# A change to a kernel

A Trainium2 kernel in Tile. Each change is traced through the code before it is run; then its result is given, and at the end why.

## The inputs

From the reference program:

~~~python
D_MODEL = 1024
BATCH = 1
SEQ = 1024
DEPTH = 1
D_MIX = D_MODEL
ATTN_HEADS = 8
ATTN_KV_HEADS = 2
ATTN_HEAD_DIM = 64
ATTN_GROUP = ATTN_HEADS // ATTN_KV_HEADS
WINDOW = 128
BLOCK = 128
N_BUCKETS = 32
MAX_DISTANCE = 128
GDN_HEADS = 4
GDN_HEAD_DIM = 128
CONV_K = 5
CHUNK = 64
N_DIR = 2
D_FF = 4 * D_MODEL
EPS = 1e-6
ATTN_Q = ATTN_HEADS * ATTN_HEAD_DIM
ATTN_KV = ATTN_KV_HEADS * ATTN_HEAD_DIM
GDN_W = GDN_HEADS * GDN_HEAD_DIM
D_IN = ATTN_Q + 2 * ATTN_KV + 4 * GDN_W + 2 * N_DIR * GDN_HEADS
SPLIT_POINTS = (ATTN_Q,
                ATTN_Q + ATTN_KV,
                ATTN_Q + 2 * ATTN_KV,
                ATTN_Q + 2 * ATTN_KV + 3 * GDN_W,
                ATTN_Q + 2 * ATTN_KV + 4 * GDN_W,
                ATTN_Q + 2 * ATTN_KV + 4 * GDN_W + N_DIR * GDN_HEADS)
N_BRANCH = 3
BRANCH_WIDTH = D_MODEL // 2
POOL_WINDOWS = (2, 4, 8, 16)
N_POOL_GROUPS = len(POOL_WINDOWS)
POOL_GROUP = BRANCH_WIDTH // N_POOL_GROUPS
CONV_K_2 = 3
SB_HEAD_DIM = 64
def setup_inputs(seed=0):
    out = dict(first_inputs(seed))
    for name, value in second_inputs(seed + 1).items():
        if name != "x":
            out[name + "_2"] = value
    return out
def setup_inputs(seed=0):
    import zlib
    import numpy as np
    out = dict(_drawn_inputs(seed))
    spreads = {}
    factors = {'norm_mix_w': 2.724,
     'attn_sink': 64.0,
     'gdn_norm_w': 4.465,
     'conv_b_2': 8.0,
     'norm_ffn_w': 8.0}
    for name, (base, spread) in spreads.items():
        noise = np.random.default_rng([zlib.crc32(name.encode()), seed]).standard_normal(out[name].shape)
        drawn = base * np.exp(spread * noise) if base else spread * noise
        out[name] = __import__('jax').numpy.asarray(drawn.astype(out[name].dtype))
    for name, factor in factors.items():
        out[name] = (out[name] * factor).astype(out[name].dtype)
    return out
~~~

## The kernel

This version passes the check below. Parts that the changes do not touch are left out, as marked.

~~~python
from contextlib import ExitStack
import numpy as np
import concourse.bass as bass
import concourse.tile as tile
from concourse import mybir
from concourse._compat import with_exitstack
F32 = mybir.dt.float32
F32R = mybir.dt.float32r
AF = mybir.ActivationFunctionType
ALU = mybir.AluOpType
AX = mybir.AxisListType
PSUM = bass.MemoryType.PSUM
DRAM = bass.MemoryType.DRAM
P = 128
T = 1024
NEG = -1e30
EPS = 1e-6
_BACK = [0, 1, 2, 3, 4, 5, 6, 7, 8, 8, 8, 8] + [9] * 4 + [10] * 7 + [11] * 9 + [12] * 14 + [13] * 18 + [14] * 27 + [15] * 38
def _bucket(rel):
    return _BACK[abs(rel)] + (16 if rel > 0 else 0)
def _constants():
    i = np.arange(P)
    row, col = i[:, None], i[None, :]
    up = (row <= col).astype(np.float32)
# ... lines 25 to 35 left out
    for u in range(512):
        r = u - 255
        if abs(r) <= 128:
            rel[_bucket(r), u] = 1.0
        else:
            rel[32:, u] = NEG
    return {"cst": np.ascontiguousarray(cst), "rel": rel}
@with_exitstack
def tile_hybrid_layers(ctx, tc, a, out):
    nc = tc.nc
    act, dve, gp, pe, sp = nc.scalar, nc.vector, nc.gpsimd, nc.tensor, nc.sync
    dma = sp.dma_start
    put = act.dma_start
    def pool(c, name, bufs=1, **k):
        k.setdefault("reuse_waits", "tile")
        return c.enter_context(tc.tile_pool(name=name, bufs=bufs, **k))
    act.preload_act_table_set("natural_log_exp_and_others")
    cp = pool(ctx, "const")
    sm = pool(ctx, "small", 4)
    wp = pool(ctx, "weights")
    tp = pool(ctx, "tmp", 4)
    pmc = ctx.enter_context(ExitStack())
    pm = [pool(pmc, "pmm", 2, space=PSUM)]
    dr = pool(ctx, "dram", 1, space=DRAM)
    def scratch(name, shape):
        return dr.tile(shape, F32, name=name, tag=name)
    def tmp(tag="t", bufs=3):
        return tp.tile([P, 512], F32, name=tag, tag=tag, bufs=bufs)
    def f32(x):
        return x.bitcast(F32)
    ident = cp.tile([P, P], F32, name="ident")
    dma(ident, a["cst"][:, 0:P])
    cc = cp.tile([P, 4], F32, name="cc")
    dve.memset(cc[:, 0:1], 1.0)
    dve.memset(cc[:, 1:2], 1.28e-10)
    dve.memset(cc[:, 2:3], -0.5)
    dve.memset(cc[:, 3:4], 0.5)
    one, c_gdn, mhalf, phalf = (cc[:, j : j + 1] for j in range(4))
    junk = cp.tile([P, 512], F32, name="junk")
    def split(H, L, src, eng=None):
        act.copy(H, src)
        (eng or dve).tensor_sub(L, src, f32(H))
    busy = [False]
    def weight(src, n=1):
        raw = wp.tile([P, 512], F32, name="raw", tag="raw", bufs=3)
        dma(raw.rearrange("p (k m) -> p k m", k=n), src.rearrange("(k p) m -> p k m", p=P))
        H, L = (wp.tile([P, 512], F32R, name=f"w{q}", tag=f"w{q}", bufs=8) for q in "hl")
        if busy[0]:
            dve.tensor_copy(H, raw)
            gp.tensor_sub(L, raw, f32(H))
        else:
            split(H, L, raw, gp)
        return H, L
    def rows(W, k, c0):
        return weight(W[k * P : (k + 1) * P, c0 : c0 + 512])
    def cols(W, c0, n, K=8):
        g = [weight(W[k * P : (k + n) * P, c0 : c0 + 512 // n], n) for k in range(0, K, n)]
        def tile_of(k, m):
            c = (k % n) * (512 // n) + m * P
            return tuple(x[:, c : c + P] for x in g[k // n])
        return tile_of
    def dense(*args, **kw):
        for _ in dense_parts(*args, **kw):
            pass
    def dense_parts(W, c0, n, acts, epi, K=8, by_half=False):
        g = cols(W, c0, n, K)
        M = 4 // n
        for m, h in [(m, h) for h in range(2) for m in range(M)] if by_half else [(m, h) for m in range(M) for h in range(2)]:
            ps = acc512()
            for k in range(K):
                mm3(ps, g(k, m), acts[k][h], k == 0, k == K - 1)
                if k < K - 1:
                    yield
            epi(m, h, ps)
            yield
    def mm3(ps, A, B, first, last, asl=slice(None), bsl=slice(None)):
        pe.matmul(ps, A[0][:, asl], B[0][:, bsl], start=first, stop=False)
        pe.matmul(ps, A[0][:, asl], B[1][:, bsl], start=False, stop=False)
        pe.matmul(ps, A[1][:, asl], B[0][:, bsl], start=False, stop=last)
    def acc512():
        return pm[0].tile([P, 512], F32, name="mm", tag="mm")
    def sigmoid(s, x):
        act.activation(s, x, AF.Exp, scale=-1.0)
        dve.tensor_scalar(s, s, 1e18, 1.0, op0=ALU.min, op1=ALU.add)
        act.activation(s, s, AF.Ln)
        act.activation(s, s, AF.Exp, scale=-1.0)
    def rstd_of(halves):
        st = sm.tile([P, 8], F32, name="st", tag="st")
        for j in range(2):
            act.activation(junk, halves[j], AF.Square, accum_out=st[:, j : j + 1])
        return rstd_from(st)
    def rstd_from(sums):
        st = sm.tile([P, 8], F32, name="st2", tag="st2")
        dve.tensor_add(st[:, 2:3], sums[:, 0:1], sums[:, 1:2])
        dve.tensor_scalar(st[:, 3:4], st[:, 2:3], 1.0 / T, EPS, op0=ALU.mult, op1=ALU.add)
        gp.tensor_tensor(st[:, 4:5], st[:, 3:4], mhalf, op=ALU.pow)
        return st[:, 4:5]
    def to_units(halves, rs, i, wb, U, banks):
        cs = slice((i % 4) * P, (i % 4) * P + P)
        for j in range(2):
            xs = tmp()
            dve.scalar_tensor_tensor(xs, halves[j], rs, wb[:, 512 * j : 512 * j + 512], op0=ALU.mult, op1=ALU.mult)
            ps = banks[j]
            for q in range(4):
                pe.transpose(ps[:, q * P : q * P + P], xs[:, q * P : q * P + P], ident)
            H, L = (u[:, :, cs] for u in U[i // 4][j])
            pq = ps.rearrange("p (k t) -> p k t", k=4)
            act.copy(H, pq)
            dve.tensor_sub(L, pq, f32(H))
    def units(pl, name):
        return [[(pl.tile([P, 4, 512], F32R, name=f"{name}h", tag=name), pl.tile([P, 4, 512], F32R, name=f"{name}l", tag=name))
                 for _ in range(2)] for _ in range(2)]
    def kts(U, n=8):
        return [[tuple(u[:, k % 4, :] for u in U[h][k // 4]) for h in range(2)] for k in range(n)]
# ... lines 150 to 158 left out
    xbq_d = [[scratch(f"{n}{d}_d", [8, 4, P, P]) for d in range(2)] for n in ("inv", "key", "qry")]
    rb = ctx.enter_context(ExitStack())
    mk = pool(rb, "masks")
    gates = pool(rb, "gates")
    masks = mk.tile([P, 5, P], F32, name="masks")
# ... lines 164 to 166 left out
    G = {n: gates.tile([P, 2, 8, 4], F32, name=f"G{n}", tag=f"G{n}") for n in
         ("gc", "gl", "beta", "eg", "ed", "el", "br")}
    NR = gates.tile([P, 8, 4], F32, name="NR")
    R2 = gates.tile([P, 8, 4], F32, name="R2")
    SS = gates.tile([P, 8, 4], F32, name="SS")
    bc = gates.tile([P, 24], F32, name="bc")
    cw = gates.tile([P, 5, 12], F32, name="cw")
    gnw = gates.tile([P, 1], F32, name="gnw")
    pb = ctx.enter_context(ExitStack())
    pg = pool(pb, "pg", 2, space=PSUM)
    def bank():
        return pg.tile([P, 512], F32, name="g", tag="g")
    def bank2():
        return pg.tile([P, 512], F32, name="g2", tag="g2", bufs=2)
    halves = pg.tile([P, 2, 4, 64], F32, name="gi", tag="gi", bufs=1)
    def bank3():
        return pg.tile([P, 512], F32, name="g3", tag="g3", bufs=1)
    vap = pool(rb, "va")
    VA = vap.tile([P, 8, 2, 2, 64], F32R, name="VA")
    AB = vap.tile([P, 8, 16], F32, name="AB")
    sx = ctx.enter_context(ExitStack())
    xp = pool(sx, "xn", 8, side="right")
    s1 = ctx.enter_context(ExitStack())
    cvp = pool(s1, "cv", 4)
    ip = pool(s1, "inv", 1)
    up = pool(s1, "up", 2)
    def up_tile(tag, n=1, bufs=None):
        bufs = bufs or 2
        t = up.tile([P, n, 512], F32, name=tag, tag=tag, bufs=bufs)
        return t[:, 0, :] if n == 1 else t
    XU = units(xp, "xn")
    XN = kts(XU)
    wb = ip.tile([P, T], F32, name="wb", tag="U", bufs=2)
    for i in range(8):
        hx = cvp.tile([P, T + 4], F32, name="cv", tag="cv")[:, :T].rearrange("p (j c) -> p j c", j=2) if 0 < i < 5 else up_tile("e", 2)
# ... lines 202 to 207 left out
    def conv_epi(seg, dst):
        def epi(m, h, ps):
            if h == 0:
                cv = cvp.tile([P, T + 4], F32, name="cv", tag="cv")
# ... lines 212 to 218 left out
            for hh in range(2):
# ... lines 220 to 222 left out
                if seg == 1:
                    act.activation(acc, cv[:, o : o + 512], AF.Copy, scale=cw[:, 0, c : c + 1])
                else:
                    dve.tensor_scalar(acc, cv[:, o : o + 512], cw[:, 0, c : c + 1], None, op0=ALU.mult)
                for t in range(1, 5):
# ... lines 228 to 233 left out
    def q_epi(m, h, ps):
        t = tmp()
        act.activation(t, ps, AF.Copy, scale=0.125)
        put(qa_d[m * P : (m + 1) * P, h * 512 : (h + 1) * 512], t)
    def k_epi(m, h, ps):
        t = up_tile("tq")
        act.copy(t, ps)
        put(ka_d[:, h * 512 : (h + 1) * 512], t)
    def kv_epi(m, h, ps):
# ... lines 243 to 250 left out
        H, L = (VA[:, 4 * h : 4 * h + 4, :, s, :] for s in range(2))
# ... lines 252 to 254 left out
    def ab_epi(m, h, ps):
        t = up_tile("tq")
        act.copy(t[:32], ps[:32])
        pt = bank()
        for q in range(4):
            pe.transpose(pt[:, q * 32 : q * 32 + 32], t[:32, q * P : q * P + P], ident[:32, :32])
        ab = pt[:, :P].rearrange("p (i s c) -> p i s c", i=4, s=2)
        act.copy(AB[:, 4 * h : 4 * h + 4, :], ab[:, :, 0])
        dve.tensor_add(AB[:, 4 * h : 4 * h + 4, :], AB[:, 4 * h : 4 * h + 4, :], ab[:, :, 1])
    raw = wp.tile([P, 512], F32, name="raw", tag="raw", bufs=3)
    dma(raw[:, 0:P].rearrange("p (k m) -> p k m", k=8), W1[:, 2816:2832].rearrange("(k p) m -> p k m", p=P))
    WAB = wp.tile([P, 512], F32R, name="wh", tag="wh", bufs=8)[:, 0 : 2 * P].rearrange("p (k s m) -> p k s m", k=8, s=2)
    split(WAB[:, :, 0], WAB[:, :, 1], raw[:, 0:P].rearrange("p (k m) -> p k m", k=8), gp)
    cr = tmp()
    dma(cr[:60, 0:P], a["conv_w"][0].rearrange("t (j p) -> (t j) p", p=P))
    ps = bank()
    pe.transpose(ps[:, 0:60], cr[:60, 0:P], ident[:60, :60])
    dve.tensor_copy(cw, ps[:, 0:60].rearrange("p (t j) -> p t j", t=5))
    dma(masks, a["cst"][:, P : 6 * P].rearrange("p (m c) -> p m c", c=P))
# ... lines 274 to 277 left out
    for h in range(2):
# ... lines 279 to 282 left out
        ab_epi(0, h, ps)
    def project(c0, epi):
        for j in range(2):
            dense(W1, c0 + 256 * j, 2, XN, lambda m, h, ps, j=j: epi(2 * j + m, h, ps))
    A8 = AB[:, :, 0:8].rearrange("p c (d h) -> p d c h", d=2)
    B8 = AB[:, :, 8:16].rearrange("p c (d h) -> p d c h", d=2)
    def b24(c):
        return bc[:, c : c + 8].rearrange("p (d o h) -> p d o h", d=2, o=1).to_broadcast([P, 2, 8, 4])
# ... lines 291 to 303 left out
    for d in range(2):
        pe.matmul(ps[:, 32 * d : 32 * d + 32], tri[d], w1[:, d].rearrange("p c h -> p (c h)"), start=True, stop=True)
    pe.matmul(ps[:, 64:128], ones, w1.rearrange("p d c h -> p (d c h)"), start=True, stop=True)
    flat = {n: G[n].rearrange("p d c h -> p (d c h)") for n in G}
    dve.tensor_copy(flat["gc"], ps[:, 0:64])
# ... lines 309 to 321 left out
    def chunk_of(src, c, tag):
        t = up_tile(tag)
        dma(t.rearrange("p (h c) -> p h c", h=4), src[:, :, c * P : (c + 1) * P].rearrange("h p c -> p h c"))
        return t
    def hs(h):
        return slice(h * P, (h + 1) * P)
    def by_head(x):
        return x.rearrange("p (h c) -> p h c", h=4)
# ... lines 330 to 340 left out
    z4 = ip.tile([P, P], F32, name="z4")
# ... lines 342 to 344 left out
    for c in range(8):
# ... lines 346 to 360 left out
        for h in range(4):
            pe.matmul(kk[:, hs(h)], kT[:, hs(h)], kT[:, hs(h)], start=True, stop=True)
        e = up_tile("e", 2)
        dma(e, e_d[c].rearrange("d i j -> i d j"))
# ... lines 365 to 370 left out
    for d in range(2):
        U = ip.tile([P, 32, 32], F32, name="U", tag="U", bufs=2)
        X = ip.tile([P, 32, 32], F32, name="X", tag="X", bufs=2)
        M = ip.tile([P, 31, 31], F32, name="M", tag="M", bufs=2)
# ... lines 375 to 380 left out
        for s in range(1, 32):
            i = 31 - s if d == 0 else s
            r = slice(i + 1, 32) if d == 0 else slice(0, i)
            m = M.rearrange("p a b -> p (a b)")[:, : s * s].rearrange("p (a b) -> p a b", a=s)
            (gp if d else dve).tensor_tensor(m, U[:, i, r].unsqueeze(1).to_broadcast([P, s, s]),
                                             X[:, r, r].rearrange("p j c -> p c j"), op=ALU.mult)
            dve.tensor_reduce(X[:, i, r], m, axis=AX.X, op=ALU.add)
        for b in range(4):
            r = slice(32 * b, 32 * b + 32)
            dma(xbq_d[0][d].rearrange("c h i j -> (c h) i j")[:, r, r], X[r])
    dense(W1, 512, 2, XN, kv_epi, by_half=True)
    rbt = tmp()
    dma(rbt[:32, 0:8], a["rel_bias"])
    oh = tmp()
    dma(oh[:32], a["rel"][0:32])
    ps = bank()
    pe.matmul(ps[:8, :], rbt[:32, 0:8], oh[:32], start=True, stop=True)
    ml = tmp()
    dma(ml[:8], a["rel"][32:40])
# ... lines 400 to 402 left out
    def z_epi(m, h, ps):
        t = tmp()
        act.copy(t, ps)
        put(zs_d[m * P : (m + 1) * P, h * 512 : (h + 1) * 512], t)
    PV, PQ, PZ, PA = (1792, conv_epi(2, gv_d)), (768, conv_epi(0, gq_d)), (2304, z_epi), (0, q_epi)
# ... lines 408 to 418 left out
    for c in (0, 7, 1, 6, 2, 5, 3, 4):
        kT, qT = chunk_of(gk_d, c, "kT"), chunk_of(gq_d, c, "qT")
        ps = bank2()
        for h in range(4):
            pe.matmul(ps[:, hs(h)], kT[:, hs(h)], qT[:, hs(h)], start=True, stop=True)
        e = up_tile("e", 2)
        dma(e, e_d[c].rearrange("d i j -> i d j"))
        for d in range(2):
# ... lines 427 to 429 left out
            put(xbq_d[2][d][c].rearrange("h i j -> i h j"), by_head(e[:, d]))
    s1.close()
    s2 = ctx.enter_context(ExitStack())
    xb = pool(s2, "xb", 3)
    ut = pool(s2, "ut", 6)
# ... lines 435 to 437 left out
    def ldt(tag="l1", bufs=None):
        return ld.tile([P, 512], F32, name=tag, tag=tag, bufs=bufs)
    def utt():
        return ut.tile([P, 512], F32, name="ut", tag="ut")
    def scaled(eng, o, x, g):
        eng.tensor_tensor(o.rearrange("p (h c) -> p h c", h=4), x.rearrange("p (h c) -> p h c", h=4),
                          g.unsqueeze(2).to_broadcast([P, 4, P]), op=ALU.mult)
    state = [None, None]
    OC = {}
    def chunk(step, d):
        return step if d == 0 else 7 - step
    inv = {}
    def invert(step, d):
        c = chunk(step, d)
        Xt, Bt = (xb.tile([P, 512], F32, name=n, tag=n, bufs=b) for n, b in (("X", XB), ("B", 3)))
        for n, t in enumerate((Xt, Bt)):
            dma(by_head(t), xbq_d[n][d][c].rearrange("h i j -> i h j"))
        X, B = by_head(Xt), by_head(Bt)
# ... lines 456 to 458 left out
        def blocks(x, n, q):
            return x.rearrange("p h (r q c) -> p h r q c", q=2, c=n)[:, :, :, q]
# ... lines 461 to 486 left out
        for h in range(4):
            pe.matmul(p2[:, h], Qs[:, h], X[:, h, rb], start=True, stop=True)
        dve.tensor_sub(X[ra, :, rb], X[ra, :, rb], p2[ra])
        inv[step, d] = X
    def advance(step, d):
        c = chunk(step, d)
        X = inv.pop((step, d))
        KQt = ldt("KQ", KV)
        KQ = by_head(KQt)
        dma(KQ, xbq_d[2][d][c].rearrange("h i j -> i h j"))
        kv = ld.tile([P, 2, 512], F32, name="kv", tag="kv", bufs=KV)
        dma(kv, kv_d[c].rearrange("n i j -> i n j"))
        k, v = kv[:, 0, :], kv[:, 1, :]
        S = state[d]
# ... lines 501 to 503 left out
        if S is not None:
# ... lines 505 to 511 left out
            for h in range(4):
                pe.matmul(ps[:, hs(h)], kT[:, hs(h)], S[:, hs(h)], start=True, stop=True)
            for h in range(4):
                dve.scalar_tensor_tensor(v[:, hs(h)], ps[:, hs(h)], G["eg"][:, d, c, h : h + 1], v[:, hs(h)],
# ... lines 516 to 518 left out
        for h in range(4):
            pe.matmul(ps[:, hs(h)], X[:, h], v[:, hs(h)], start=True, stop=True)
        vr = utt()
        act.copy(vr, ps)
        yield
        if step < 7:
            ps = bank2()
            for h in range(4):
                pe.matmul(ps[:, hs(h)], k[:, hs(h)], vr[:, hs(h)], start=True, stop=True)
            S2 = stp.tile([P, 512], F32, name="S", tag="S")
            if S is None:
                dve.tensor_copy(S2, ps)
            else:
                for h in range(4):
                    dve.scalar_tensor_tensor(S2[:, hs(h)], S[:, hs(h)], G["el"][:, d, c, h : h + 1], ps[:, hs(h)],
                                             op0=ALU.mult, op1=ALU.add)
            state[d] = S2
        yield
        ps = bank2()
        for h in range(4):
            if S is not None:
                pe.matmul(ps[:, hs(h)], S[:, hs(h)], qT[:, hs(h)], start=True, stop=False)
            pe.matmul(ps[:, hs(h)], vr[:, hs(h)], KQ[:, h], start=S is None, stop=True)
        if c not in OC:
            OC[c] = op.tile([P, 512], F32, name="oc", tag="oc")
            act.copy(OC[c], ps)
        else:
            dve.tensor_add(OC[c], OC[c], ps)
    def both(stage, step):
        runs = [stage(step, d) for d in range(2)]
        while runs:
            runs = [r for r in runs if next(r, True) is None]
    XB, KV, LOOK = 6, 2, 2
    for t in range(8 + LOOK):
# ... lines 553 to 557 left out
    project(*PZ)
    sx.close()
    s3 = ctx.enter_context(ExitStack())
    ap_ = pool(s3, "attn", side="right")
    for kv in range(2):
        bias = ap_.tile([P, 4, 384], F32, name="bias", tag="bias")
        w = wide_d[4 * kv : 4 * kv + 4]
        dma(bias, bass.AP(w.tensor, w.offset + 127, [[511, P], [P * 512, 4], [1, 384]]))
        KH, KL = (ap_.tile([P, T], F32R, name="KH", tag="KH", bufs=2) for _ in range(2))
        KR = ap_.tile([P, 4, 384], F32, name="KR", tag="S", bufs=3).rearrange("p a b -> p (a b)")[:, :T]
# ... lines 568 to 570 left out
        for n in range(8):
            j0, j1 = (P if n == 0 else 0), (256 if n == 7 else 384)
            nk = j1 - j0
            t0 = (n - 1) * P + j0
            R = ap_.tile([P, 512], F32, name="R", tag="R", bufs=1)
# ... lines 576 to 578 left out
            Q = ap_.tile([P, 512], F32R, name="Q", tag="Q", bufs=2)
            act.copy(Q, R)
            gp.tensor_sub(Q[64:], R[64:], f32(Q[64:]))
            st = sm.tile([P, 24], F32, name="sa", tag="sa")
            S = ap_.tile([P, 4, 384], F32, name="S", tag="S", bufs=3)
            for h in range(4):
                ps = acc512()
                pe.matmul(ps[:, :nk], Q[:, hs(h)], KH[:, t0 : t0 + nk], start=True, stop=False)
                pe.matmul(ps[:, :nk], Q[:, hs(h)], KL[:, t0 : t0 + nk], start=False, stop=True)
                dve.tensor_tensor_reduce(S[:, h, :nk], ps[:, :nk], bias[:, h, j0:j1], 1.0, NEG, ALU.add, ALU.max,
                                         st[:, h : h + 1])
            snk = bc[:, 16 + 4 * kv : 20 + 4 * kv]
            dve.tensor_tensor(st[:, 4:8], st[:, 0:4], snk, op=ALU.max)
            dve.tensor_scalar(st[:, 8:12], st[:, 4:8], -1.0, None, op0=ALU.mult)
            dve.tensor_add(st[:, 12:16], snk, st[:, 8:12])
            act.activation(st[:, 12:16], st[:, 12:16], AF.Exp)
            for h in range(4):
                act.activation(S[:, h, :nk], S[:, h, :nk], AF.Exp, bias=st[:, 8 + h : 9 + h],
                               accum_out=st[:, 16 + h : 17 + h])
            dve.tensor_add(st[:, 16:20], st[:, 16:20], st[:, 12:16])
            dve.reciprocal(st[:, 20:24], st[:, 16:20])
            if n % 2:
                for h in range(4):
                    act.activation(S[:, h, :nk], S[:, h, :nk], AF.Copy, scale=st[:, 20 + h : 21 + h])
            else:
                gp.tensor_tensor(S[:, :, :nk], S[:, :, :nk], st[:, 20:24].unsqueeze(2).to_broadcast([P, 4, nk]), op=ALU.mult)
            po = bank3()
            nb = nk // P
            for b in range(nb):
# ... lines 608 to 610 left out
                H, L = (ap_.tile([P, 512], F32R, name="PT", tag="PT", bufs=4) for _ in range(2))
                split(H, L, ps)
                v = VA[:, t0 // P + b, kv].rearrange("p s d -> p (s d)")
                pe.matmul(po, v, H, start=b == 0, stop=False)
                pe.matmul(po, v, L, start=False, stop=b == nb - 1)
            t2 = tmp()
            act.copy(t2[0:64], po[64:128])
# ... lines 618 to 621 left out
            put(at_d[n, :, 2 * kv : 2 * kv + 2, :], o[:, 0:256].rearrange("p (b q) -> p b q", b=2))
    s3.close()
    hpc = ctx.enter_context(ExitStack())
    hp = pool(hpc, "h", 16, side="right")
    s4 = ctx.enter_context(ExitStack())
    gu = pool(s4, "gu", 4)
    WO = a["w_out"][0]
    Hs = {}
    for n in range(2):
        g = [rows(WO, k, 512 * n) for k in range(4)]
        for i in range(8):
            raw = gu.tile([P, 512], F32, name="ar", tag="ar", bufs=2)
            dma(raw, at_d[i].rearrange("p k q -> p (k q)"))
            u = gu.tile([P, 512], F32R, name="auh", tag="gu"), gu.tile([P, 512], F32R, name="aul", tag="gu")
            split(u[0], u[1], raw)
            ps = acc512()
            for k in range(4):
# ... lines 639 to 641 left out
            Hs[i, n] = hp.tile([P, 512], F32, name="h", tag="h")
# ... lines 643 to 645 left out
    for c in order:
        o = OC[c]
        qT = gu.tile([P, 512], F32, name="l1", tag="l1")
        dma(qT.rearrange("p (h c) -> p h c", h=4), gq_d[:, :, c * P : (c + 1) * P].rearrange("h p c -> p h c"))
        zt = gu.tile([P, 512], F32, name="l1", tag="l1")
        dma(zt.rearrange("p (h c) -> p h c", h=4), zs_d[:, c * P : (c + 1) * P].rearrange("(h p) c -> p h c", h=4))
        act.activation(qT, qT, AF.Square, scale=0.128)
        zg = gu.tile([P, 512], F32, name="l1", tag="l1")
        sigmoid(zg, zt)
        gp.tensor_mul(zt, zt, zg)
        s = gu.tile([P, 512], F32, name="l1", tag="l1")
        act.activation(s, o, AF.Square)
        gp.tensor_add(s, s, qT)
        ps = bank()
        pe.matmul(ps, ones, s, start=True, stop=True)
        act.activation(s, ps, AF.Ln, bias=c_gdn, scale=1.0 / P)
        act.activation(s, s, AF.Exp, scale=-0.5)
        dve.scalar_tensor_tensor(o, o, gnw, s, op0=ALU.mult, op1=ALU.mult)
        gp.tensor_mul(o, o, zt)
        u = gu.tile([P, 512], F32R, name="guh", tag="gu"), gu.tile([P, 512], F32R, name="gul", tag="gu")
        split(u[0], u[1], o)
        for n in range(2):
            ps = acc512()
            for k in range(4):
                mm3(ps, u, g[n][k], k == 0, k == 3, asl=hs(k))
            dve.tensor_add(Hs[c, n], Hs[c, n], ps)
    s4.close()
    s2.close()
    rb.close()
    pb.close()
    pmc.close()
    F1, F2 = a["w_ffn_in"][0], a["w_ffn_out"][0]
    pf = ctx.enter_context(ExitStack())
    pm[0] = pool(pf, "pff", 6, space=PSUM)
    ptc = ctx.enter_context(ExitStack())
    pt = pool(ptc, "ptr", 2, space=PSUM)
    h_d, hid_d = scratch("h_d", [T, 1024]), scratch("hid_d", [4096, T])
    x2_d = scratch("x2_d", [T, 1024])
    sv_d = scratch("sv_d", [T, 512])
    W2 = a["w_in_2"][0]
    s5 = ctx.enter_context(ExitStack())
    xsp = pool(s5, "xs", 14)
    txc = ctx.enter_context(ExitStack())
    txp = pool(txc, "tx", 1)
    wb = txp.tile([P, 1024], F32, name="wb", tag="wb")
    dma(wb, a["norm_ffn_w"][0].partition_broadcast(P))
    EARLY = 3
    def xtile(name, dt=F32R):
        return xsp.tile([P, 4, 512], dt, name=name, tag="xs")
    def pair(name):
        return xtile(name + "h"), xtile(name + "l")
    def spare(name):
        return hp.tile([P, 512], F32, name=name, tag="h")
    def tx():
        return spare("tx").rearrange("p (k t) -> p k t", k=4)
    B00f, B10f = xtile("x00", F32), xtile("x10", F32)
    B00, B10, B11, T2, T1, T3, T4 = (None,) * 7
    def halved(U, cs, src, eng):
        act.copy(U[0][:, :, cs], src)
        eng.tensor_sub(U[1][:, :, cs], src, f32(U[0][:, :, cs]))
    def operand(src, eng):
        H, L = (wp.tile([P, 512], F32R, name=f"w{q}", tag=f"w{q}", bufs=8).rearrange("p (k m) -> p k m", k=4) for q in "hl")
        act.copy(H, src)
        eng.tensor_sub(L, src, f32(H))
        return H, L
    def accumulate(ps, A, B, first):
        for k in range(4):
            for n, (x, y) in enumerate(((0, 0), (0, 1), (1, 0))):
                pe.matmul(ps, A[x][:, k], B[y][:, k], start=first and k + n == 0, stop=k == 3 and n == 2,
                          skip_group_check=not first)
    first = []
    def half(c0, A00, A01, mu, ht):
        pa, pb_ = acc512(), acc512()
        accumulate(pa, operand(A00, gp), B00, True)
        m1 = mu("m1")
        act.copy(m1, pa)
        accumulate(pb_, operand(A01, gp), B10, True)
        hidden(pb_, m1, c0, 0, ht)
        return pa
    def hidden(ps, other, row, h, ht):
        t = ht("ht")
        dve.tensor_add(t, other, ps)
        dve.scalar_tensor_tensor(t, t, 0.0, t, op0=ALU.max, op1=ALU.mult)
        put(hid_d[row : row + P, 512 * h : 512 * h + 512], t)
    for p, i in enumerate(order):
# ... lines 731 to 734 left out
        for j in range(2):
# ... lines 736 to 738 left out
            ps = pt.tile([P, 512], F32, name="g", tag="g")
            for q in range(4):
                pe.transpose(ps[:, q * P : q * P + P], xs[:, q * P : q * P + P], ident)
            pq.append(ps.rearrange("p (k t) -> p k t", k=4))
        if p < 4:
            if p == 0:
                B00, B10 = pair("b00"), pair("b10")
            for U, Uf, src in ((B00, B00f, pq[0]), (B10, B10f, pq[1])):
                act.copy(Uf[:, :, cs], src)
                halved(U, cs, src, dve)
            if p == 3:
                for g in range(EARLY):
                    A = []
                    for j in range(2):
                        raw = wp.tile([P, 512], F32, name="raw", tag="raw", bufs=3).rearrange("p (k m) -> p k m", k=4)
                        dma(raw, F1[512 * j : 512 * j + 512, 256 * g : 256 * g + P].rearrange("(k p) m -> p k m", p=P))
                        A.append(raw)
                    first.append(half(256 * g, *A, spare, spare))
            continue
        if p == 4:
            B11, T2, T1, T3, T4 = (pair(n) for n in ("b11", "t2", "t1", "t3", "t4"))
        b11, t1, t2, t3, t4 = (tx() for _ in range(5))
        act.copy(b11, pq[1])
        dve.tensor_sub(t1, pq[0], B00f[:, :, cs])
        dve.tensor_sub(t3, b11, pq[0])
        halved(B11, cs, pq[1], dve)
        dve.tensor_sub(t2, b11, t1)
        halved(T2, cs, t2, gp)
        dve.tensor_sub(t4, B10f[:, :, cs], t2)
        halved(T1, cs, t1, dve)
        halved(T3, cs, t3, gp)
        halved(T4, cs, t4, dve)
    txc.close()
    hpc.close()
    f1 = ctx.enter_context(ExitStack())
    fp = pool(f1, "f1", 4, side="right")
    def blocks_of(W, c0):
        R = []
        for j in range(2):
            r = fp.tile([P, 4, 2 * P], F32, name="raw4", tag="raw4", bufs=4)
            dma(r, W[512 * j : 512 * j + 512, c0 : c0 + 2 * P].rearrange("(k p) m -> p k m", p=P))
            R.append(r)
        A00, A10, A01, A11 = R[0][:, :, :P], R[0][:, :, P:], R[1][:, :, :P], R[1][:, :, P:]
        return A00, A01, A10, A11
    def st():
        return fp.tile([P, 4, P], F32, name="sum", tag="sum", bufs=6)
    def mu(name):
        return fp.tile([P, 512], F32, name=name, tag="mu", bufs=4)
    def ht(name):
        return fp.tile([P, 512], F32, name=name, tag="ht", bufs=4)
    def strassen(g):
        c0 = 256 * g
        A00, A01, A10, A11 = blocks_of(F1, c0)
        pa = first[g] if g < EARLY else half(c0, A00, A01, mu, ht)
        S1, S2, S3, S4 = (st() for _ in range(4))
        dve.tensor_add(S1, A10, A11)
        dve.tensor_sub(S2, S1, A00)
        accumulate(pa, operand(S2, dve), T2, False)
        u2 = mu("u2")
        act.copy(u2, pa)
        pc = acc512()
        accumulate(pc, operand(S1, dve), T1, True)
        dve.tensor_sub(S3, A00, A10)
        accumulate(pa, operand(S3, gp), T3, False)
        u3 = mu("u3")
        act.copy(u3, pa)
        hidden(pc, u3, c0 + P, 1, ht)
        pd = acc512()
        accumulate(pd, operand(A11, dve), T4, True)
        hidden(pd, u3, c0 + P, 0, ht)
        dve.tensor_sub(S4, A01, S2)
        accumulate(pc, operand(S4, dve), B11, False)
        hidden(pc, u2, c0, 1, ht)
    for g in range(16):
        strassen(g)
    f1.close()
    s5.close()
    ptc.close()
    pf.close()
    pf = ctx.enter_context(ExitStack())
    pm[0] = pool(pf, "pff2", 6, space=PSUM)
    pt = pool(pf, "ptr2", 2, space=PSUM)
    hpc = ctx.enter_context(ExitStack())
    hp = pool(hpc, "h2", 16, side="right")
    xup = pool(ctx, "units", 8)
    s5 = ctx.enter_context(ExitStack())
    hid = pool(s5, "hid", 22)
    wbp = pool(s5, "normw", 1)
    def normw(v):
        w = wbp.tile([P, 1024], F32, name="wb", tag="wb")
        dma(w, v.partition_broadcast(P))
        return w
    Hs = {}
    tiles = [(n, p) for n in range(2) for p in range(8)]
    for c in range(8):
        D = {}
        for k in range(4):
            raw = hid.tile([P, 1024], F32, name="hr", tag="hr", bufs=3)
            dma(raw, hid_d[(4 * c + k) * P : (4 * c + k + 1) * P, :])
            for h in range(2):
                D[k, h] = tuple(hid.tile([P, 512], F32R, name="hid", tag="hid") for _ in range(2))
                split(*D[k, h], raw[:, 512 * h : 512 * h + 512])
        g = [[rows(F2, 4 * c + k, 512 * n) for k in range(4)] for n in range(2)]
        for n, p in tiles if c < 7 else [(n, p) for p in range(8) for n in range(2)]:
# ... lines 843 to 845 left out
            if c == 0:
                Hs[order[p], n] = hp.tile([P, 512], F32, name="h", tag="h")
                act.copy(Hs[order[p], n], ps)
            else:
                dve.tensor_add(Hs[order[p], n], Hs[order[p], n], ps)
        for n, p in tiles[4 * (c - 2) : 4 * (c - 1)] if 2 <= c < 6 else ():
            r = tmp()
            dma(r, h_d[order[p] * P : (order[p] + 1) * P, 512 * n : 512 * n + 512])
# ... lines 854 to 856 left out
    wg = wbp.tile([P, 1024], F32, name="wg", tag="wg")
    dma(wg, a["pre_norm_g_2"][0].partition_broadcast(P))
    HU = units(xup, "u")
    HH = kts(HU)
    for i in order:
        hv = [Hs[i, 0], Hs[i, 1]]
        rs = rstd_of(hv)
        for n in range(2):
            dve.scalar_tensor_tensor(hv[n], hv[n], rs, wf[:, 512 * n : 512 * n + 512], op0=ALU.mult, op1=ALU.mult)
            put(x2_d[i * P : (i + 1) * P, 512 * n : 512 * n + 512], hv[n])
        to_units(hv, rstd_of(hv), i, wg, HU, [pt.tile([P, 512], F32, name="g", tag="g") for _ in range(2)])
    BLOCK = [(slice(0, 96), slice(0, 96)), (slice(96, 97), slice(P - 1, P)), (slice(97, P), slice(96, P - 1))]
    g = []
    for k in range(8):
        raw = wp.tile([P, 512], F32, name="raw", tag="raw", bufs=3)
        dma(raw, W2[k * P : (k + 1) * P, 4096:4608])
        g.append(tuple(hid.tile([P, 512], F32R, name="hid", tag="hid") for _ in range(2)))
        split(*g[k], raw, gp)
    for i in order:
        ps = acc512()
        for k in range(8):
            mm3(ps, HH[k][i // 4], g[k], k == 0, k == 7, asl=hs(i % 4))
        t = tmp()
        act.copy(t, ps)
        for to, fr in BLOCK:
            put(sv_d[i * P + to.start : i * P + to.stop, :], t[fr])
    s5.close()
    hpc.close()
    pf.close()
    sq_d, sk_d, sg_d = (scratch(f"s{n}_d", [512, T]) for n in "qkg")
    y_d = [scratch(f"y{n}_d", [512, T]) for n in range(3)]
    pb2 = ctx.enter_context(ExitStack())
    pm[0] = pool(pb2, "pm2", 3, space=PSUM)
    pl, pS, pO = (pool(pb2, n, b, space=PSUM) for n, b in (("pl", 1), ("pS", 2), ("pO", 2)))
    s6 = ctx.enter_context(ExitStack())
    cp2 = pool(s6, "const2")
    kq = pool(s6, "kq")
    ch = pool(s6, "chain")
    mx = pool(s6, "mix")
    sm2 = cp2.tile([P, 2, P], F32, name="sm2")
    dma(sm2, a["cst"][:, 6 * P : 8 * P].rearrange("p (m c) -> p m c", c=P))
    upto = cp2.tile([P, P], F32R, name="upto")
    act.copy(upto, sm2[:, 0])
    neg2 = sm2[:, 1]
    cnt = cp2.tile([P, 4, 16], F32, name="cnt")
    dma(cnt, a["cst"][:, 8 * P : 8 * P + 64].rearrange("p (g c) -> p g c", c=16))
    cw2 = cp2.tile([P, 3, 4], F32, name="cw2")
    dma(cw2, a["conv_w_2"][0].rearrange("t (j p) -> p t j", p=P))
    cb2 = cp2.tile([P, 4], F32, name="cb2")
    dma(cb2, a["conv_b_2"][0].rearrange("(j p) -> p j", p=P))
    psc = cp2.tile([P, 4], F32, name="psc")
    dma(psc, a["pool_scale_2"][0].rearrange("(j p) -> p j", p=P))
    def mt(tag="mx", bufs=4):
        return mx.tile([P, 512], F32, name=tag, tag=tag, bufs=bufs)
    pwr = mt()
    dma(pwr.rearrange("p (g d) -> p g d", g=4), a["pool_w_2"][0].rearrange("g c d -> c g d"))
    PW = tuple(cp2.tile([P, 512], F32R, name=f"PW{n}") for n in "hl")
    split(*PW, pwr)
    def s_epi(dst, scale, m0):
        def epi(m, h, ps):
            t = tmp()
            if dst is sk_d:
                for to, fr in BLOCK:
                    act.copy(t.rearrange("p (b c) -> p b c", b=4)[:, :, to], ps.rearrange("p (b c) -> p b c", b=4)[:, :, fr])
            else:
                act.activation(t, ps, AF.Copy, scale=scale)
            put(dst[(m0 + m) * P : (m0 + m + 1) * P, 512 * h : 512 * h + 512], t)
        return epi
# ... lines 925 to 928 left out
    def ct(name, dt=F32, bufs=2):
        return ch.tile([P, 512], dt, name=name, tag=name, bufs=bufs)
    heads, queries = {}, {}
    def prepare(hd, half):
        r = slice(64 * hd, 64 * hd + 64)
        if hd not in heads:
            K = kq.tile([P, T], F32R, name="K", tag="K", bufs=2)
            V = kq.tile([P, 8, 2, 64], F32R, name="V", tag="V", bufs=2)
            heads[hd] = K, V
            for n in range(2):
                c = slice(512 * n, 512 * n + 512)
                R = tmp()
# ... lines 941 to 949 left out
        R = tmp()
        for s in range(2):
            dma(R[64 * s : 64 * s + 64], sq_d[r, 512 * half : 512 * half + 512])
        Q = [kq.tile([P, 512], F32R, name="Q", tag=f"Q{n}", bufs=3) for n in range(2)]
        split(*Q, R, gp)
        queries[hd, half] = Q
    def stream(hd, half):
        r = slice(64 * hd, 64 * hd + 64)
        qc = slice(512 * half, 512 * half + 512)
        (K, V), Q = heads[hd], queries[hd, half]
        kbs = list(range(4 * half + 3, -1, -1))
        N = len(kbs)
        cut = [slice(max(0, P * kb - 512 * half), 512) for kb in kbs]
        st = {}
        def logits(j):
            kb, cs = kbs[j], cut[j]
            l = pl.tile([P, 512], F32, name="l", tag="l")
# ... lines 967 to 969 left out
            c = cs.start
            if kb >= 4 * half:
                dve.tensor_add(u[:, c : c + P], l[:, c : c + P], neg2)
                c += P
# ... lines 974 to 978 left out
            dve.scalar_tensor_tensor(e[:, cs], u[:, cs], 0.0, e[:, cs], op0=ALU.max, op1=ALU.add)
            st[j] = u, e
        def closing(j):
            (u, e), cs = st[j], cut[j]
            if j:
                cp = cut[j - 1]
                dve.tensor_sub(e[96:97, cp], e[96:97, cp], Sb[0][0:1, cp])
            eH, eL = ct("eh", F32R, EB), ct("el", F32R, EB)
            dve.tensor_copy(eH[:, cs], e[:, cs])
            dve.tensor_sub(eL[:, cs], e[:, cs], f32(eH[:, cs]))
            st[j] = u, (eH, eL)
        def sums(j):
            Sb[0] = pS.tile([P, 512], F32, name="S", tag="S")
            for n, x in enumerate(st[j][1]):
                pe.matmul(Sb[0][:, cut[j]], upto, x[:, cut[j]], start=n == 0, stop=n == 1)
        def weights(j):
            u, cs = st[j][0], cut[j]
            dve.tensor_add(u[:, cs], u[:, cs], Sb[0][:, cs])
            act.activation(u[:, cs], u[:, cs], AF.Exp)
            uH, uL = ct("uh", F32R), ct("ul", F32R)
            dve.tensor_copy(uH[:, cs], u[:, cs])
            gp.tensor_sub(uL[:, cs], u[:, cs], f32(uH[:, cs]))
            st[j] = st[j] + ((uH, uL),)
        def values(j):
            for x in st.pop(j)[2]:
                pe.matmul(Ob[:, cut[j]], V[:, kbs[j]].rearrange("p s d -> p (s d)"), x[:, cut[j]], start=False, stop=True,
                          skip_group_check=True)
        Sb = [None]
        logits(0)
        yield
        yield
        for j in range(1, N + 1):
# ... lines 1011 to 1014 left out
            if j == 2:
                Ob = pO.tile([P, 512], F32, name="O", tag="O")
                dve.memset(Ob, 0.0)
            if j >= 2:
                values(j - 2)
            sums(j - 1)
            weights(j - 1)
            yield
# ... lines 1023 to 1027 left out
    FILL, EB = (0, 1), 3
    turns, free = [], [0, 2]
    for hd in range(8):
        for half in (1, 0):
            n = min(range(2), key=lambda n: free[n])
            start, length = free[n], 5 + 4 * half
            run = stream(hd, half)
            turns.append((start - 1.5, n, lambda hd=hd, half=half: prepare(hd, half), True))
            for t in range(length + 1):
                turns += [(start + t, n, lambda run=run: next(run, None), k in FILL) for k in range(2)]
            free[n] += length
    turns = [t[2:] for t in sorted(turns, key=lambda x: x[:2])]
    busy[0] = True
    def gated(ps, y, dst, scale=None):
        x = mt()
        sigmoid(x, ps)
        dve.tensor_mul(x, x, ps)
        if scale is not None:
            dve.scalar_tensor_tensor(x, y, scale, x, op0=ALU.mult, op1=ALU.mult)
        elif y is not None:
            gp.tensor_mul(x, x, y)
        put(dst, x)
    AHEAD, LEAD, SPARE = 8, 24, 24
    ga_d = scratch("ga_d", [AHEAD * P, T])
    def others():
        for q in range(4):
            w, before_, pooled = 2 << q, {}, {}
            def pv_epi(m, h, ps, q=q, w=w, prev=before_, pooled=pooled):
                v = mx.tile([P, 528], F32, name="v", tag="v", bufs=2)
                if h == 0:
                    gp.memset(v[:, 0:16], 0.0)
                else:
                    gp.tensor_copy(v[:, 0:16], prev[0][:, 512:528])
                act.copy(v[:, 16:], ps)
                prev[h] = v
                s, b = v, 1
                while b < w:
                    f = 16 - (w - 2 * b)
                    n = mx.tile([P, 528], F32, name="sums", tag="sums", bufs=2)
# ... lines 1067 to 1070 left out
                if h == 0:
                    z = sm.tile([P, 16], F32, name="z16", tag="z16")
# ... lines 1073 to 1075 left out
            def pg_epi(m, h, ps, q=q, pooled=pooled):
                H, L = (mx.tile([P, 512], F32R, name="pool", tag=f"p{n}", bufs=1) for n in "HL")
                split(H, L, pooled[h])
                pp = acc512()
                mm3(pp, PW, (H, L), True, True, asl=hs(q))
                gated(ps, pp, y_d[0][q * P : (q + 1) * P, 512 * h : 512 * h + 512], psc[:, q : q + 1])
            yield from dense_parts(W2, q * P, 4, HH, pv_epi)
            def sg_epi(m, h, ps, q=q):
                gated(ps, None, sg_d[q * P : (q + 1) * P, 512 * h : 512 * h + 512])
            yield from dense_parts(W2, 4608 + q * P, 4, HH, sg_epi)
            yield from dense_parts(W2, 512 + q * P, 4, HH, pg_epi)
        for j in range(4):
            X, Z, Y = {}, {}, {}
            def cx_epi(m, h, ps, X=X):
                X[h] = mt()
                act.copy(X[h], ps)
            def cc_epi(m, h, ps, j=j, X=X, Z=Z, Y=Y):
                z = mx.tile([P, 528], F32, name="z", tag="v", bufs=2)
                if h == 0:
                    gp.memset(z[:, 0:16], 0.0)
                else:
                    gp.tensor_copy(z[:, 0:16], Z[0][:, 512:528])
                Z[h] = z
                dve.tensor_mul(z[:, 16:], ps, X[h])
                y = Y[h] = mt()
                dve.tensor_scalar(y, z[:, 14:526], cw2[:, 0, j : j + 1], cb2[:, j : j + 1], op0=ALU.mult, op1=ALU.add)
                for t in range(1, 3):
                    dve.scalar_tensor_tensor(y, z[:, 14 + t : 526 + t], cw2[:, t, j : j + 1], y, op0=ALU.mult, op1=ALU.add)
            def cb_epi(m, h, ps, Y=Y):
                dve.tensor_mul(Y[h], Y[h], ps)
            def cg_epi(m, h, ps, j=j, Y=Y):
                gated(ps, Y[h], y_d[1][j * P : (j + 1) * P, 512 * h : 512 * h + 512])
# ... lines 1108 to 1110 left out
            def ga_epi(_, h, ps, m=m):
                x = mt()
                sigmoid(x, ps)
                put(ga_d[m * P : (m + 1) * P, 512 * h : 512 * h + 512], x)
# ... lines 1115 to 1122 left out
        for _ in fill:
# ... lines 1124 to 1133 left out
    A = {}
    for n in range(3):
        Y = {}
        for h in range(2):
            for k in range(4):
                raw = gt.tile([P, 512], F32, name="yr", tag="yr", bufs=2)
                dma(raw, y_d[n][k * P : (k + 1) * P, 512 * h : 512 * h + 512])
                if n == 2:
                    raw2 = gt.tile([P, 512], F32, name="yr", tag="yr", bufs=2)
                    dma(raw2, sg_d[k * P : (k + 1) * P, 512 * h : 512 * h + 512])
                    gp.tensor_mul(raw, raw, raw2)
                Y[k, h] = tuple(yp.tile([P, 512], F32R, name="y", tag="y", bufs=20) for _ in range(2))
                split(*Y[k, h], raw)
        for m in range(8):
# ... lines 1148 to 1150 left out
            for h in range(2):
                s = gt.tile([P, 512], F32, name="s", tag="s", bufs=4)
# ... lines 1153 to 1162 left out
                if n == 0:
                    A[m, h] = ac.tile([P, 512], F32, name="a", tag="a")
# ... lines 1165 to 1168 left out
    MU = units(xup, "u")
    MG = kts(MU)
# ... lines 1171 to 1175 left out
    wb = fo.tile([P, 1024], F32, name="wb")
    dma(wb, a["post_norm_g_2"][0].partition_broadcast(P))
    zst = fo.tile([P, 8, 2], F32, name="zst")
    Z = {}
    for n in range(2):
        g = [rows(a["w_out_2"][0], k, 512 * n) for k in range(8)]
        for i in range(8):
# ... lines 1183 to 1186 left out
            if n == 0:
                Z[i] = fo.tile([P, 512], F32, name="z", tag="z", bufs=8)
# ... lines 1189 to 1191 left out
            xr = fo.tile([P, 1024], F32, name="xr", tag="xr", bufs=4)
# ... lines 1193 to 1201 left out
_INS = ["x", "norm_mix_w", "w_in", "rel_bias", "attn_sink", "conv_w", "gdn_a_log", "gdn_dt_bias", "gdn_norm_w",
        "w_out", "norm_ffn_w", "w_ffn_in", "w_ffn_out", "norm_final_w", "pre_norm_g_2", "w_in_2", "pool_w_2",
        "pool_scale_2", "conv_w_2", "conv_b_2", "w_branch_2", "w_out_2", "post_norm_g_2"]
def kernel(**inputs):
# ... lines 1206 to 1213 left out
    for name, v in arrays.items():
        aps[name[3:]] = nc.dram_tensor(name, v.shape, mybir.dt.from_np(v.dtype), kind="ExternalInput").ap()
    out = nc.dram_tensor("out_0", (1, T, 1024), F32, kind="ExternalOutput").ap()
# ... lines 1217 to 1221 left out
~~~

## The check

Each version is built for the chip and then run in the instruction-level simulator with its race detector on. The run must end, and the outputs must be finite and agree with the reference within bounds. A version can fail by a data race, a semaphore race, a deadlock, NaN or inf, wrong values, a read of memory that it has not written, or a refusal by the build. The simulator fills memory that was never written with NaN and refuses most reads of bytes that still belong to an earlier tile. Tile gives a tile its slot at its first write; tiles of one tag take their slots in the order in which the code first writes them, while other ready work may be reordered; a deadlock over slots is found when the kernel is built. The race detector takes semaphore waits and drains, with what follows from them, as order. Queue order serves between TensorE's matmuls and transposes, except in the row-tile case below; on another engine it does not order a compute instruction's write after an earlier compute instruction's read, whatever the distance. It also counts as data races, when nothing orders them, two engines on one PSUM bank and 32-partition quadrant, reads included; two matmuls from different row tiles of one tiling mode into one bank and quadrant; and two Pool instructions in which different Q7 cores both read or both write the same 16 partitions, the cores being counted from each operand's start partition. A wait on an engine's compute instruction covers its earlier compute instructions. Most reads of SBUF or PSUM bytes last written under another tensor's name are refused, padding included.

## Change 1, to the kernel above

~~~diff
--- before.py
+++ after.py
@@ -76,8 +76,10 @@
         act.copy(H, src)
         (eng or dve).tensor_sub(L, src, f32(H))
     busy = [False]
+    def raw_tile():
+        return wp.tile([P, 1024], F32, name="raw", tag="raw", bufs=4)
     def weight(src, n=1):
-        raw = wp.tile([P, 512], F32, name="raw", tag="raw", bufs=3)
+        raw = raw_tile()[:, :512]
         dma(raw.rearrange("p (k m) -> p k m", k=n), src.rearrange("(k p) m -> p k m", p=P))
         H, L = (wp.tile([P, 512], F32R, name=f"w{q}", tag=f"w{q}", bufs=8) for q in "hl")
         if busy[0]:
@@ -261,7 +263,7 @@
         ab = pt[:, :P].rearrange("p (i s c) -> p i s c", i=4, s=2)
         act.copy(AB[:, 4 * h : 4 * h + 4, :], ab[:, :, 0])
         dve.tensor_add(AB[:, 4 * h : 4 * h + 4, :], AB[:, 4 * h : 4 * h + 4, :], ab[:, :, 1])
-    raw = wp.tile([P, 512], F32, name="raw", tag="raw", bufs=3)
+    raw = raw_tile()
     dma(raw[:, 0:P].rearrange("p (k m) -> p k m", k=8), W1[:, 2816:2832].rearrange("(k p) m -> p k m", p=P))
     WAB = wp.tile([P, 512], F32R, name="wh", tag="wh", bufs=8)[:, 0 : 2 * P].rearrange("p (k s m) -> p k s m", k=8, s=2)
     split(WAB[:, :, 0], WAB[:, :, 1], raw[:, 0:P].rearrange("p (k m) -> p k m", k=8), gp)
@@ -713,6 +715,19 @@
             for n, (x, y) in enumerate(((0, 0), (0, 1), (1, 0))):
                 pe.matmul(ps, A[x][:, k], B[y][:, k], start=first and k + n == 0, stop=k == 3 and n == 2,
                           skip_group_check=not first)
+    def blocks_of(W, c0):
+        R = []
+        for j in range(2):
+            r = raw_tile().rearrange("p (k m) -> p k m", k=4)
+            dma(r, W[512 * j : 512 * j + 512, c0 : c0 + 2 * P].rearrange("(k p) m -> p k m", p=P))
+            R.append(r)
+        return R[0][:, :, :P], R[1][:, :, :P], R[0][:, :, P:], R[1][:, :, P:]
+    def sums(A, st):
+        A00, A01, A10, A11 = A
+        S1, S2 = st(), st()
+        dve.tensor_add(S1, A10, A11)
+        dve.tensor_sub(S2, S1, A00)
+        return A, S2, operand(S2, dve), operand(S1, dve)
     first = []
     def half(c0, A00, A01, mu, ht):
         pa, pb_ = acc512(), acc512()
@@ -748,12 +763,15 @@
                 halved(U, cs, src, dve)
             if p == 3:
                 for g in range(EARLY):
-                    A = []
-                    for j in range(2):
-                        raw = wp.tile([P, 512], F32, name="raw", tag="raw", bufs=3).rearrange("p (k m) -> p k m", k=4)
-                        dma(raw, F1[512 * j : 512 * j + 512, 256 * g : 256 * g + P].rearrange("(k p) m -> p k m", p=P))
-                        A.append(raw)
-                    first.append(half(256 * g, *A, spare, spare))
+                    if g == 0:
+                        A = blocks_of(F1, 0)
+                    else:
+                        raw = raw_tile().rearrange("p (k m) -> p k m", k=8)
+                        dma(raw, F1[:, 256 * g : 256 * g + P].rearrange("(k p) m -> p k m", p=P))
+                        A = raw[:, 0:4], raw[:, 4:8]
+                    first.append(half(256 * g, *A[:2], spare, spare))
+                    if g == 0:
+                        sums0 = sums(A, tx)
             continue
         if p == 4:
             B11, T2, T1, T3, T4 = (pair(n) for n in ("b11", "t2", "t1", "t3", "t4"))
@@ -772,32 +790,26 @@
     hpc.close()
     f1 = ctx.enter_context(ExitStack())
     fp = pool(f1, "f1", 4, side="right")
-    def blocks_of(W, c0):
-        R = []
-        for j in range(2):
-            r = fp.tile([P, 4, 2 * P], F32, name="raw4", tag="raw4", bufs=4)
-            dma(r, W[512 * j : 512 * j + 512, c0 : c0 + 2 * P].rearrange("(k p) m -> p k m", p=P))
-            R.append(r)
-        A00, A10, A01, A11 = R[0][:, :, :P], R[0][:, :, P:], R[1][:, :, :P], R[1][:, :, P:]
-        return A00, A01, A10, A11
-    def st():
-        return fp.tile([P, 4, P], F32, name="sum", tag="sum", bufs=6)
     def mu(name):
         return fp.tile([P, 512], F32, name=name, tag="mu", bufs=4)
     def ht(name):
         return fp.tile([P, 512], F32, name=name, tag="ht", bufs=4)
+    def st():
+        return fp.tile([P, 4, P], F32, name="sum", tag="sum", bufs=6)
     def strassen(g):
         c0 = 256 * g
-        A00, A01, A10, A11 = blocks_of(F1, c0)
-        pa = first[g] if g < EARLY else half(c0, A00, A01, mu, ht)
-        S1, S2, S3, S4 = (st() for _ in range(4))
-        dve.tensor_add(S1, A10, A11)
-        dve.tensor_sub(S2, S1, A00)
-        accumulate(pa, operand(S2, dve), T2, False)
+        if g == 0:
+            pa, ((A00, A01, A10, A11), S2, O2, O1) = first[g], sums0
+        else:
+            A = blocks_of(F1, c0)
+            pa = first[g] if g < EARLY else half(c0, *A[:2], mu, ht)
+            (A00, A01, A10, A11), S2, O2, O1 = sums(A, st)
+        accumulate(pa, O2, T2, False)
         u2 = mu("u2")
         act.copy(u2, pa)
         pc = acc512()
-        accumulate(pc, operand(S1, dve), T1, True)
+        accumulate(pc, O1, T1, True)
+        S3, S4 = st(), st()
         dve.tensor_sub(S3, A00, A10)
         accumulate(pa, operand(S3, gp), T3, False)
         u3 = mu("u3")
@@ -868,7 +880,7 @@
     BLOCK = [(slice(0, 96), slice(0, 96)), (slice(96, 97), slice(P - 1, P)), (slice(97, P), slice(96, P - 1))]
     g = []
     for k in range(8):
-        raw = wp.tile([P, 512], F32, name="raw", tag="raw", bufs=3)
+        raw = raw_tile()[:, :512]
         dma(raw, W2[k * P : (k + 1) * P, 4096:4608])
         g.append(tuple(hid.tile([P, 512], F32R, name="hid", tag="hid") for _ in range(2)))
         split(*g[k], raw, gp)
~~~

### Trace

1. The diff, hunk by hunk.
- `raw_tile()` is new: pool `weights`, tag `raw`, shape [P, 1024] F32, bufs=4. `weight` takes `[:, :512]` of it.
- The WAB load takes a whole `raw_tile()`.
- `blocks_of` moves from `fp` (tag `raw4`, bufs=4) to tag `raw`. The new `sums(A, st)` computes S1 and S2 and makes both operands (tags `wh`, `wl`).
- In the early loop at p == 3, g=0 loads full blocks and keeps `sums0 = sums(A, tx)`, with S1 and S2 in `hp` tag `h`. g=1 and g=2 load one [P, 8, 128] tile each.
- `strassen` uses `sums0` for g=0 and calls `sums` otherwise. S3 and S4 are allocated later.
- The `W2` load in the second norm part takes `raw_tile()[:, :512]`.

2. Shapes and names. `raw_tile().rearrange("p (k m) -> p k m", k=4)` gives [128, 4, 256], which matches `c0 : c0 + 2 * P`. With k=8 it gives [128, 8, 128], matching `F1[:, 256 * g : 256 * g + P]`; `raw[:, 0:4]` holds input rows 0..511 and `raw[:, 4:8]` rows 512..1023, the former two tiles. `blocks_of` returns A00, A01, A10, A11 in the old order, and `half(c0, *A[:2], ...)` gets A00 and A01. `tx()` gives [P, 4, 128], the shape `operand` needs. The inner `sums(j)` of `stream` is local and does not disturb the outer one. The values close as equal to the old ones.

3. Unwritten bytes. Does anything read columns 512..1023 of a `raw` tile where only 512 were loaded? `weight` reads only its sliced `raw`, the WAB split reads `raw[:, 0:P]`, and the `W2` loop splits the slice. None reads further.

4. Slots of tag `raw`. g=0 takes two slots and keeps them until `strassen(0)`, since A10 is read for S3 and A01 for S4. g=1 and g=2 take the other two and free them after their operands. `strassen(1)` takes those two. `strassen(2)` takes the two of `strassen(0)`, whose last reader is its S4. No cycle appears.

5. Slots of `wh`/`wl`, bufs=8. Early: A00, A01, S2, S1 for g=0, then two each for g=1 and g=2, 8 in all. The S3 operand of `strassen(0)` takes the slot of g=0's A00, read long before. This closes.

6. Slots of `xs`, bufs=14, against a count of 16 (B00f, B10f and seven pairs). First writes at p=4 run B11, T2, T1, T3, T4, so T4 is the 15th and 16th. It can wait until the p=7 reads of B00f and B10f, while each t4 tile stays in tag `h`. In `h` at p=4: 8 remaining Hs tiles, S2, and 5 `tx` tiles make 14 of 16. At p=7: 2 Hs, S2, 3 old t4 and 5 new make 11. It fits with S2 held.

7. Lifetime of S2. `sums0` holds S2 in a tile of `hp`. `hpc.close()` runs after the p loop, and `fp = pool(f1, "f1", 4, side="right")` opens on the same side. Then `strassen(0)` still executes `dve.tensor_sub(S4, A01, S2)`. This is a read of a tile whose pool is closed. `fp` holds mu 8, ht 8 and sum 12 KiB, 28 KiB over the former 32 KiB of `hp`. A new tile on S2's bytes must wait for that read. If the waited-for tile is S4 itself, the wait closes on itself. The printed lines do not settle whether it does. This is a possible fault, not an established one. O2 and O1 lie in `wp`, which stays open, and the `first[g]` banks lie in `pf`, also open.

8. Space: tag `raw` grows from 3 × 2048 = 6144 to 4 × 4096 = 16384 bytes per partition, 10240 more for the whole kernel, because `wp` is opened on `ctx`. The removed `raw4` (4 × 4096 = 16384) gives space back only while `f1` is open. The FFN-in part while `hp` is open, in bytes: xs 114688, hp 32768, txp 4096, weights 32768 + 16384 = 49152, tmp 6144, const 512 + 32 + 2048 = 2592, small about 896. Total 210336. The Trainium skill's SBUF page gives about 208 KiB usable, so this part fits by about 2,500 bytes on the printed tiles.

9. The FFN-out part, where `f1` and its old `raw4` are closed. Open together are `xup`, `hp` (h2), `hid` and `wbp`:
- `xup = pool(ctx, "units", 8)`, tiles [P, 4, 512]: 8 × 8192 = 65536
- `h2`, 16 × 2048 = 32768
- `hid`, tag `hid` 22 × 2048 = 45056
- `hr`, 3 × 4096 = 12288
- `wbp`, `wb` 4096 and `wg` 4096 = 8192

These sum to 163840. Base before the change: weights 32768 + 6144 = 38912, tmp 6144, const 2592, small 896, together 48544. Before: 212384, under the about 208 KiB usable by about 450 bytes, consistent with the passing code.

10. After the change the same part needs 212384 + 10240 = 222624 bytes, which is about 9,800 over the about 208 KiB usable. Could the pools fail to coexist? `HU = units(xup, "u")` is written in the loop that reads `Hs` (h2), `wg` and `wf`, and the following loops take `hid` tiles and read `HH`; `s5.close()` and `hpc.close()` come only after them. So they are open together. Could left and right pools share bytes? Both are live at once. Hidden lines can only add tiles to these pools. One thing could raise the limit: lines 1206 to 1213 of `kernel` are left out and might change the descriptor reserve; nothing printed does so.

11. Engines. `operand(S2, dve)` does an ACT copy and a DVE subtract in SBUF, as before. All DMAs come from SP or ACT and touch SBUF and DRAM only. No new PSUM bank pairing appears. These close.

12. Ranking. The space shortage in the FFN-out part, 222624 bytes against about 208 KiB, is met when the build places the pools, before any instruction runs and on every schedule. The S2 read after `hpc.close()` comes behind it. The forecast is that the build refuses the kernel for lack of SBUF space; were the limit higher, the S2 lifetime could be the next place to fail.

Verdict before the run: the build refuses it (chance of passing: 8 in 100).

### Result

The version was refused by the build.

~~~text
ValueError: Not enough space for pool "up" with 40 kb per partition, max_allocated=0 in MemoryType.SB. There was 32.75 kb per partition left
  Pool allocated at kernel.py:51
  line 1230, in kernel: tile_hybrid_layers(tc, aps, out)
~~~

## Trying a fix

Step 8 found the cause: tag `raw` grows by 10 kb for the whole kernel. Pool "up" needs 40 kb and finds 32.75, so 42.75 sufficed before. Steps 9 and 10 named another part. A repair can confine the wide tiles to FFN-in; step 7's S2 can be mended too.

~~~diff
--- before.py
+++ after.py
@@ -77,6 +77,11 @@
         (eng or dve).tensor_sub(L, src, f32(H))
     busy = [False]
+    raws = [None, 512]
+    def open_raw(name, bufs, width):
+        c = ctx.enter_context(ExitStack())
+        raws[:] = pool(c, name, bufs), width
+        return c
     def raw_tile():
-        return wp.tile([P, 1024], F32, name="raw", tag="raw", bufs=4)
+        return raws[0].tile([P, raws[1]], F32, name="raw", tag="raw")
     def weight(src, n=1):
         raw = raw_tile()[:, :512]
@@ -160,4 +165,5 @@
     e_d = scratch("e_d", [8, 2, P, 512])
     xbq_d = [[scratch(f"{n}{d}_d", [8, 4, P, P]) for d in range(2)] for n in ("inv", "key", "qry")]
+    rawc = open_raw("raw1", 3, 512)
     rb = ctx.enter_context(ExitStack())
     mk = pool(rb, "masks")
@@ -686,4 +692,6 @@
     sv_d = scratch("sv_d", [T, 512])
     W2 = a["w_in_2"][0]
+    rawc.close()
+    rawc = open_raw("raw2", 4, 1024)
     s5 = ctx.enter_context(ExitStack())
     xsp = pool(s5, "xs", 14)
@@ -800,5 +808,8 @@
         c0 = 256 * g
         if g == 0:
-            pa, ((A00, A01, A10, A11), S2, O2, O1) = first[g], sums0
+            pa, ((A00, A01, A10, A11), _, O2, O1) = first[g], sums0
+            S2 = st()
+            dve.tensor_add(S2, A10, A11)
+            dve.tensor_sub(S2, S2, A00)
         else:
             A = blocks_of(F1, c0)
@@ -827,4 +838,6 @@
     s5.close()
     ptc.close()
+    rawc.close()
+    rawc = open_raw("raw3", 3, 512)
     pf.close()
     pf = ctx.enter_context(ExitStack())
~~~

Outside FFN-in the raw pool is again 3 × 2048 bytes, so "up" and FFN-out regain their former space. FFN-in keeps 4 × 4096 and totals 210336 bytes, under about 208 KiB. The raw pools close after the left pools above them. S2 is rebuilt in `fp` by the same arithmetic, so nothing of `hp` is read after its close. The risks are unprinted tiles in FFN-in and slot waits in the early group. Chance of passing: 82 in 100.

The patched version passed the check.

The run confirms that the wide tiles fit once they are confined to FFN-in. The patched version was not run on a chip. The patch cures the fault by holding less space, and the early sums stay. In return the `raw` slots are no longer one set for the whole kernel but three pools opened in turn, and S2 is rebuilt with two more `dve` instructions. No run tested that rebuild alone, so step 7's fault stays unproven. No other place to mend shows.

## Why change 1 failed

The deciding rule, borne out by the message, is that a pool's whole size must fit in what the open pools leave, wherever the larger tiles are used. `wp = pool(ctx, "weights")` stays open to the end of the kernel, so every phase pays for the growth, though only the Strassen loads need the wide tiles. Before the change, a margin of 2.75 KiB beyond what `up` asks protected these lines.

On a chip. The build refuses this version, so no program exists and nothing reaches a chip.

The trace in hindsight. The forecast of a refusal for lack of SBUF space was right. Step 8 holds: 10240 more bytes lie in `wp` throughout. The sums of steps 9 and 10 recount from the printed tiles, but the build stopped before the FFN-out part, so its overflow was not run. Step 12 is false where it says that the shortage "in the FFN-out part" is the one met: the build stops in the first phase, which the trace did not sum. Step 7's read of S2 after `hpc.close()` was not reached either, and its outcome stays open. The patched version does not have that read, since `S2 = st()` takes a tile of the open pool `fp`.

To carry over. When a change widens a tag or adds buffers in a pool opened for the whole kernel, add the growth to every phase that shares memory with it, the earliest full one first, and not only to the phase that uses the larger tiles.
